# A change to a kernel

A Trainium2 kernel in Tile for eight cores. Each change is traced through the code before it is run; then its result is given, and at the end why.

## The inputs

From the reference program:

~~~python
D_MODEL = 1024
BATCH = 1
SEQ = 512
DEPTH = 1
CHUNK = 64
Q_BLOCK = 128
EPS = 1e-6
H_A = 4
DH_A = 64
W_A = H_A * 2 * DH_A
H_B = 8
DH_B = 64
W_B = H_B * DH_B
H_I = 4
D_I = 64
TOPK_MAX = 256
N_MEM = 256
H_X = 4
DH_X = D_MODEL // H_X
N_GROUPS = 4
EXP_PER_GROUP = 8
N_EXPERTS = N_GROUPS * EXP_PER_GROUP
TOP_K_INNER = 2
D_EXPERT = 512
MOE_BLOCK = 256
IN_WIDTHS = (H_A * 2 * DH_A, H_A * 2 * DH_A, H_A * 2 * DH_A, H_B * DH_B, DH_B, DH_B, H_I * D_I, D_I, H_I)
D_IN = sum(IN_WIDTHS)
IN_SPLITS = tuple(sum(IN_WIDTHS[:i + 1]) for i in range(len(IN_WIDTHS) - 1))
kernel_name = "hybrid_diff_dsa_hiermoe_block"
_drawn_inputs = setup_float32
def setup_float32(seed: int = 0) -> dict:
    key = jax.random.key(0)
    ks = jax.random.split(key, 32)
    def nrm(k, shape, scale):
        return jax.random.normal(k, shape, jnp.float32) * scale
    def gain(k, shape):
        return 1.0 + 0.02 * jax.random.normal(k, shape, jnp.float32)
    L, D = DEPTH, D_MODEL
    return {
        "x": nrm(ks[0], (BATCH, SEQ, D), 1.0),
        "mem": nrm(ks[1], (BATCH, N_MEM, D), 1.0),
        "mix_norm": gain(ks[2], (L, D)),
        "w_in": nrm(ks[3], (L, D, D_IN), D ** -0.5),
        "lam_q1": nrm(ks[4], (L, DH_A), 0.1),
        "lam_k1": nrm(ks[5], (L, DH_A), 0.1),
        "lam_q2": nrm(ks[6], (L, DH_A), 0.1),
        "lam_k2": nrm(ks[7], (L, DH_A), 0.1),
        "diff_subln": gain(ks[8], (L, 2 * DH_A)),
        "w_branch_a": nrm(ks[9], (L, W_A, D), W_A ** -0.5),
        "w_branch_b": nrm(ks[10], (L, W_B, D), W_B ** -0.5),
        "w_gate": nrm(ks[11], (L, D, 2 * D), D ** -0.5),
        "b_gate": nrm(ks[12], (L, 2 * D), 0.02),
        "w_out": nrm(ks[13], (L, D, D), D ** -0.5),
        "cross_norm": gain(ks[14], (L, D)),
        "mem_norm": gain(ks[15], (L, D)),
        "w_cq": nrm(ks[16], (L, D, D), D ** -0.5),
        "w_ckv": nrm(ks[17], (L, D, 2 * D), D ** -0.5),
        "w_co": nrm(ks[18], (L, D, D), D ** -0.5),
        "ffn_norm": gain(ks[19], (L, D)),
        "w_group": nrm(ks[20], (L, D, N_GROUPS), D ** -0.5),
        "b_group": nrm(ks[21], (L, N_GROUPS), 0.01),
        "w_router": nrm(ks[22], (L, D, N_EXPERTS), D ** -0.5),
        "b_router": nrm(ks[23], (L, N_EXPERTS), 0.01),
        "w1": nrm(ks[24], (L, N_EXPERTS, D, D_EXPERT), D ** -0.5),
        "w3": nrm(ks[25], (L, N_EXPERTS, D, D_EXPERT), D ** -0.5),
        "w2": nrm(ks[26], (L, N_EXPERTS, D_EXPERT, D), D_EXPERT ** -0.5),
        "final_norm": gain(ks[27], (D,)),
    }
def setup_float32(seed=0):
    import zlib
    import numpy as np
    out = dict(_drawn_inputs(seed))
    spreads = {}
    factors = {'lam_q2': 2.759,
     'b_gate': 4.429,
     'cross_norm': 6.169,
     'mem_norm': 8.0,
     'b_group': 56.736,
     'b_router': 33.808,
     'final_norm': 9.706,
     'ffn_norm': 8.0}
    for name, (base, spread) in spreads.items():
        noise = np.random.default_rng([zlib.crc32(name.encode()), seed]).standard_normal(out[name].shape)
        drawn = base * np.exp(spread * noise) if base else spread * noise
        out[name] = __import__('jax').numpy.asarray(drawn.astype(out[name].dtype))
    for name, factor in factors.items():
        out[name] = (out[name] * factor).astype(out[name].dtype)
    return out
def setup_inputs():
    return {k: jnp.asarray(v).astype(jnp.bfloat16) for k, v in setup_float32(0).items()}
~~~

## The kernel

This version passes the check below. Parts that the changes do not touch are left out, as marked.

~~~python
import numpy as np
from concourse import mybir
import concourse.bass as bass
from concourse.alu_op_type import AluOpType as A
BF = mybir.dt.bfloat16
F32 = mybir.dt.float32
F16 = mybir.dt.float16
AF = mybir.ActivationFunctionType
AX = mybir.AxisListType
GROUPS = [list(range(8))]
CORES = ("core_a", "core_b", "hbm")
NEG = -30000.0
def input_shard_spec():
    return {
        "w1": (None, CORES, None, None),
        "w3": (None, CORES, None, None),
        "w2": (None, CORES, None, None),
    }
def _tables():
# ... lines 20 to 26 left out
    onl = np.repeat((p < 64).astype(np.float32)[:, None], 128, 1)
# ... lines 28 to 30 left out
        for hf in range(2)
    ]
    c16 = np.concatenate(
        [eye] + [s.astype(np.float32) for s in sels] + [tri, onl, np.repeat(np.repeat(np.arange(1, 65), 2)[None], 128, 0)], 1
    ).astype(np.float16)
    tab = np.zeros((8, 128, 768 + 1280 + 256), np.float16)
    for c in range(8):
        h, par = c // 2, c % 2
        sl = 2.0 ** (-2.0 * (h + 1))
        off = 0
        for t, K in enumerate((256, 512)):
            chunk = 4 * t + par + 2 * (p // 64)
            tok = 64 * chunk + p % 64
            k = np.arange(K)
            b = -sl * np.abs(tok[:, None] - k[None]) + np.where(chunk[:, None] >= k[None] // 64, 0.0, NEG)
            tab[c, :, off : off + K] = b
            off += K
        sl = 2.0 ** (-(c + 1.0))
        for i in range(4):
            K = 128 * (i + 1)
            tok = 128 * i + p
            tab[c, :, off : off + K] = -sl * np.abs(tok[:, None] - np.arange(K)[None])
            off += K
        key = (p // 64)[:, None] * 256 + np.arange(256)[None]
        tab[c, :, off:] = np.where(key // 64 <= c, 0.0, NEG)
    return eye, c32, c16, tab
ENDS = {
    "eye": 99, "c16": 99, "c32": 99, "ones": 99, "identb": 99, "mhalf": 99, "vcol": 99, "wrt32": 10, "gfrow": 99,
    "brow": 99, "vrow": 4, "wrt": 8, "x_sb": 0, "xod": 7, "win": 4, "tab": 6, "lamv": 4, "subl": 4, "mem_sb": 4,
    "wkv": 4, "wkh": 4, "wkl": 4, "memT": 4, "wg": 6, "wa": 8, "wb": 8, "wo": 8, "xgh": 6, "xgl": 6, "rb": 6,
# ... lines 61 to 69 stand in the diff
LIMIT = 212800
DOUBLE = {"sg"}
class Alloc:
    def __init__(self, pool):
        self.pool, self.phase, self.live, self.seen, self.top = pool, 0, [], {}, 0
    def tile(self, shape, dt, name, tag=None, end=None):
        key = tag or name
        sz = int(np.prod(shape[1:])) * (4 if dt == F32 else 2)
        sz = (sz + 31) // 32 * 32
        nb = 2 if key in DOUBLE else 1
        ent = self.seen.get(key)
        if ent is None or ent["end"] < self.phase:
            if end is None:
                end = ENDS.get(key, 99 if sz <= 256 else self.phase)
            assert end >= self.phase, name
            offs = []
            for _ in range(nb):
                busy = sorted((o, o + z) for o, z, e in self.live if e >= self.phase)
                if key in TOP:
                    off = LIMIT - sz
                    for a, b in sorted(busy, key=lambda t: -t[1]):
                        if b <= off:
                            break
                        off = min(off, a - sz)
                else:
                    off = 0 if sz <= 256 else 6144
                    for a, b in busy:
                        if a >= off + sz:
                            break
                        off = max(off, b)
                self.live.append((off, sz, end))
                offs.append(off)
                self.top = max(self.top, off + sz)
            ent = self.seen[key] = {"end": end, "offs": offs, "n": 0, "sz": sz}
        assert sz <= ent["sz"], name
        off = ent["offs"][ent["n"] % nb]
        ent["n"] += 1
        return self.pool.tile(shape, dt, name=name, tag=f"{key}_{off}_{self.phase}", offset=off)
def kernel(tc, ins, outs):
    nc = tc.nc
    V, S, G, T, SY = nc.vector, nc.scalar, nc.gpsimd, nc.tensor, nc.sync
# ... lines 111 to 122 left out
    sb = tc.sbuf_pool(name="sb", bufs=1)
    pp = tc.psum_pool(name="pp", bufs=8)
    with sb as sb, pp as pp, tc.manual_schedule():
        fp = wp = Alloc(sb)
        def ps_tile(dt=F32, name="ps"):
            return pp.tile([128, 512 if dt == F32 else 1024], dt, name=name, tag="ps")
# ... lines 129 to 131 left out
        for i in range(4):
            SY.dma_start(out=x_sb[:, i, :], in_=xr[:, i, :])
        eye = fp.tile([128, 128], F32, name="eye")
        S.dma_start(out=eye[:], in_=eye_d[:, :])
# ... lines 136 to 146 left out
        S.dma_start(out=vrow[0:8, :], in_=ins["mix_norm"][0].rearrange("(k p) -> k p", p=128))
        ident = eye[:]
        S.preload_act_table(AF.Exp)
        for j, nm in enumerate(["mem_norm", "cross_norm", "ffn_norm"]):
            S.dma_start(out=vrow[8 * j + 8 : 8 * j + 16, :], in_=ins[nm][0].rearrange("(k p) -> k p", p=128))
        S.dma_start(out=vrow[32:48, :], in_=ins["b_gate"][0].rearrange("(k p) -> k p", p=128))
        KBc, VBc, QI, KI, WI, QBc, QD, KD, VD = 0, 64, 128, 384, 448, 452, 516, 644, 772
        win = wp.tile([128, 8, 900], BF, name="win")
        def wslice(col, dst, n):
            SY.dma_start(
                out=win[:, :, dst : dst + n], in_=kp(w_in[0, :, col if not isinstance(col, int) else slice(col, col + n)])
            )
        for j in range(2):
            SY.dma_start(
# ... lines 161 to 163 left out
        tab = fp.tile([128, 2304], F16, name="tab")
        SY.dma_start(
# ... lines 166 to 170 left out
        SY.dma_start(out=tab[:, 0:2048], in_=tab_d[bass.ds(pid, 1), :, 0:2048].rearrange("a p f -> (a p) f"))
        c16 = fp.tile([128, 1024], F16, name="c16")
        SY.dma_start(out=c16[:], in_=c16_d[:, :])
# ... lines 174 to 177 left out
        SY.dma_start(out=c32[:], in_=c32_d[:, :])
        m1c, m2c, swp = [c32[:, 128 * j : 128 * j + 128] for j in range(3)]
        wkv = wp.tile([128, 8, 256], BF, name="wkv")
        for j in range(2):
            SY.dma_start(
# ... lines 183 to 185 left out
        SY.dma_start(out=mem_sb[:], in_=ins["mem"][0].rearrange("(i p) d -> p i d", p=128))
        def load_w(name, src, K, N, pieces=4, gate=None):
            t = wp.tile([128, K, N], BF, name=name)
            sr = kp(src)
            for j in range(pieces):
                n = K // pieces
                after(SY.dma_start(out=t[:, j * n : j * n + n, :], in_=sr[:, j * n : j * n + n, :]), gate)
            return t
        lamv = fp.tile([128, 4, 64], BF, name="lamv")
        for j, nm in enumerate(["lam_q1", "lam_k1", "lam_q2", "lam_k2"]):
# ... lines 196 to 206 left out
        identb = fp.tile([128, 128], BF, name="identb")
        V.tensor_copy(out=identb[:], in_=ident)
        vcol = fp.tile([128, 48], F32, name="vcol")
        gmix, gmem, gcr, gff, bg = vcol[:, 0:8], vcol[:, 8:16], vcol[:, 16:24], vcol[:, 24:32], vcol[:, 32:48]
        def rstd(ss, n, dim, name):
            r = fp.tile([128, n], F32, name=name)
            V.tensor_scalar(out=r[:], in0=ss, scalar1=1.0 / dim, scalar2=1e-6, op0=A.mult, op1=A.add)
            G.tensor_tensor(out=r[:], in0=r[:], in1=mhalf[:, 0:n], op=A.pow)
            return r
        junk = fp.tile([128, 2, 1024], BF, name="junk")
        ss = fp.tile([128, 8], F32, name="ss")
        for i in range(2):
            S.activation(out=junk[:, 0, :], in_=x_sb[:, i, :], func=AF.Square, accum_out=ss[:, i : i + 1])
        V.tensor_tensor_reduce(
# ... lines 221 to 226 left out
            op1=A.add,
            accum_out=ss[:, 2:3],
        )
        pst = [ps_tile(BF) for _ in range(4)]
        for i in range(4):
            for k in range(8):
                c0 = 512 * (k // 4) + 128 * i
                T.transpose(pst[k % 4][:, c0 : c0 + 128], x_sb[:, i, 128 * k : 128 * k + 128], identb[:])
        ps = ps_tile(BF)
        T.transpose(ps[:, 0:8], vrow[0:8, :], identb[0:8, 0:8])
        V.tensor_copy(out=vcol[:, 0:8], in_=ps[:, 0:8])
# ... lines 238 to 245 left out
        S.activation(out=junk[:, 0, :], in_=x_sb[:, 3, :], func=AF.Square, accum_out=ss[:, 3:4])
# ... lines 247 to 253 left out
        rs = rstd(ss[:, 0:4], 4, 1024, "rs")
        fp.phase = 1
        xo = [fp.tile([128, 8, 64], BF, name=f"xo{hl}", end=1) for hl in range(2)]
# ... lines 257 to 259 left out
        for k in range(8):
            for hl in range(2):
                for h in range(2):
                    for r, c in enumerate((KI, QBc)):
# ... lines 264 to 270 left out
        ps = ps_tile(BF)
        T.transpose(ps[:, 0:48], vrow[:], identb[0:48, 0:48])
        S.copy(out=vcol[:, 8:48], in_=ps[:, 8:48])
        cz = tab[:, 2048:2304]
        isc = fp.tile([128, 256], F32, name="isc")
        V.tensor_scalar(out=isc[:], in0=cz, scalar1=1e30, scalar2=None, op0=A.mult)
# ... lines 277 to 280 left out
        ps = ps_tile()
# ... lines 282 to 284 left out
        S.copy(out=qi[:], in_=ps[:, 0:128])
# ... lines 286 to 296 left out
        ps = ps_tile()
# ... lines 298 to 300 left out
        V.tensor_copy(out=wi[:], in_=ps[:, 0:4])
# ... lines 302 to 304 left out
        ps = ps_tile()
# ... lines 306 to 309 left out
        for r in range(2):
            rl = fp.tile([128, 512], F32, name=f"rl{r}")
            S.activation(out=rl[:], in_=psr[r][:], func=AF.Relu)
            for m in range(2):
                V.scalar_tensor_tensor(
# ... lines 315 to 319 left out
                    op1=A.add,
                )
        S.copy(out=rb[:], in_=ps[:])
        for kh in range(2):
            sl = slice(64 * kh, 64 * kh + 64)
            V.tensor_tensor(out=isc[sl, :], in0=isc[sl, :], in1=rb[sl, 256 * kh : 256 * kh + 256], op=A.mult)
        kbvs = fp.tile([128, 64], F32, name="kbvs")
        g_kb = V.tensor_tensor(out=kbvs[:], in0=pskb[:, 0:64], in1=rb[:, bass.ds(pid * 64, 64)], op=A.mult)
        kbva = fp.tile([128, 8, 64], F32, name="kbva")
        kctx = tc.collective(replica_groups=GROUPS, shared_outs=[kbva[:]], sems=1)
        kcc = kctx.__enter__()
        (krv,) = kcc.sems
        kinc = kcc.remote_dma_broadcast_einops(kbva[:], kbvs[:], remote_sem=krv, repeat="R p f -> S p R f")
        wkf = fp.tile([128, 8, 256], F32, name="wkf", end=4)
# ... lines 334 to 336 left out
        for j in range(2):
            sl = slice(4 * j, 4 * j + 4)
            G.tensor_tensor(
                out=wkf[:, sl, :], in0=wkv[:, sl, :], in1=gmem[:, sl].unsqueeze(2).to_broadcast([128, 4, 256]), op=A.mult
            )
        def wk_split(j):
            sl = slice(4 * j, 4 * j + 4)
            S.copy(out=wkh[:, sl, :], in_=wkf[:, sl, :])
            G.tensor_tensor(out=wkl[:, sl, :], in0=wkf[:, sl, :], in1=wkh[:, sl, :], op=A.subtract)
        wg = wp.tile([128, 8, 256], BF, name="wg")
        for a in range(2):
            after(
                SY.dma_start(
# ... lines 350 to 358 left out
        for r in range(2):
            SY.dma_start(out=xod[64 * r : 64 * r + 64, :], in_=ins["x"][0, bass.ds(pid * 64, 64), :])
        brow = fp.tile([128, 36], BF, name="brow")
        SY.dma_start(out=brow[:, 0:4], in_=ins["b_group"][0].partition_broadcast(128))
        SY.dma_start(out=brow[:, 4:36], in_=ins["b_router"][0].partition_broadcast(128))
        wrt = fp.tile([128, 8, 36], BF, name="wrt")
        SY.dma_start(out=wrt[:, :, 0:4], in_=kp(ins["w_group"][0]))
        SY.dma_start(out=wrt[:, :, 4:36], in_=kp(ins["w_router"][0]))
        gfrow = fp.tile([128, 2, 512], BF, name="gfrow")
        for r in range(2):
            for j, v in enumerate((ins["ffn_norm"][0, 512 * r : 512 * r + 512], ins["final_norm"][512 * r : 512 * r + 512])):
                SY.dma_start(out=gfrow[64 * r : 64 * r + 64, j, :], in_=v.partition_broadcast(64))
        wcq = load_w("wcq", ins["w_cq"][0], 8, 1024, gate=g_kb)
        fp.phase = 2
# ... lines 373 to 385 left out
        S.activation(out=cz2[:], in_=cz, func=AF.Identity, bias=negc[:])
        fp.phase = 3
# ... lines 388 to 390 left out
        for j in range(2):
            V.tensor_tensor_reduce(
# ... lines 393 to 398 left out
                op1=A.add,
                accum_out=ls[:, j : j + 1],
            )
        le = fp.tile([128, 2], F32, name="le")
        S.activation(out=le[:], in_=ls[:], func=AF.Exp)
        sub32 = fp.tile([128, 128], F32, name="sub32")
        S.activation(out=sub32[:], in_=subl[:], func=AF.Identity, scale=0.8)
# ... lines 406 to 411 left out
        ps = ps_tile()
        mm8(ps[:], wcol(KD, 128), lambda k, hl: xg[hl][:, k, :])
        kd = fp.tile([128, 512], F32, name="kd")
        S.copy(out=kd[:], in_=ps[:])
# ... lines 416 to 421 left out
        ps = ps_tile()
        mm8(ps[:, 0:256], wcol(QD, 128), lambda k, hl: own(xg[hl][:, k, :]))
        qd = fp.tile([128, 256], F32, name="qd")
        S.activation(out=qd[:], in_=ps[:, 0:256], func=AF.Identity, scale=0.125)
# ... lines 426 to 438 left out
        for kq in range(2):
            p_ = ps_tile(BF)
            for k in range(4):
                for i in range(2):
                    c0 = 256 * k + 128 * i
                    T.transpose(
                        p_[:, c0 : c0 + 128], mem_sb[:, i, 512 * kq + 128 * k : 512 * kq + 128 * k + 128], identb[:]
# ... lines 446 to 450 left out
        V.tensor_tensor(out=nlam[:], in0=le[:, 1:2], in1=le[:, 0:1], op=A.subtract)
        V.tensor_scalar(out=nlam[:], in0=nlam[:], scalar1=-0.2, scalar2=None, op0=A.add)
        qf = fp.tile([128, 512], F32, name="qf", end=4)
        qst = fp.tile([128, 512], F16, name="qst")
        qh2 = fp.tile([128, 512], F16, name="qh2", end=4)
        G.tensor_tensor(out=qf[64:128, :], in0=qraw[64:128, :], in1=rb[64:128, :], op=A.mult)
        g_exp = [None]
        def softmax_e(p_, K, name):
# ... lines 459 to 462 left out
            g_exp[0] = S.activation(out=e[:, 0:K], in_=p_[:, 0:K], func=AF.Exp, bias=nm[:], accum_out=s[:])
            return e, s
        dsc = []
        for t in range(2):
            K = 256 * (t + 1)
            pm = [ps_tile(), ps_tile()]
            for m in range(2):
                mr = slice(64 * m, 64 * m + 64)
# ... lines 471 to 477 left out
        S.activation(out=junk[:, 0, :], in_=mem_sb[:, 0, :], func=AF.Square, accum_out=ss[:, 5 : 6])
        S.activation(out=junk[:, 1, :], in_=mem_sb[:, 1, :], func=AF.Square, accum_out=ss[:, 6 : 7])
        fp.phase = 4
# ... lines 481 to 491 left out
        for t in range(2):
# ... lines 493 to 499 left out
            V.scalar_tensor_tensor(
                out=e0[:, 0:K], in0=e1[:, 0:K], scalar=rho[:], in1=e0[:, 0:K], op0=A.mult, op1=A.add
# ... lines 502 to 514 left out
        rm = rstd(ss[:, 5:7], 2, 1024, "rm")
        yas = fp.tile([128, 8, 2, 64], F16, name="yas")
        ybs = fp.tile([128, 8, 2, 64], F16, name="ybs")
        yst = []
        for t in range(2):
# ... lines 520 to 528 left out
            S.activation(out=ysq[:], in_=o_[:, 0:128], func=AF.Square, scale=r0[:], accum_out=yss[:])
            yst.append((o_, r0, yss))
        rounds(1)
        fp.phase = 5
        yrs = []
        for t in range(2):
            yr = rstd(yst[t][2][:], 1, 128, f"yr{t}")
# ... lines 536 to 546 left out
        kvh = fp.tile([128, 2, 256], F16, name="kvh")
        kvf = fp.tile([128, 256], F32, name="kvf", end=8)
# ... lines 549 to 555 left out
        S.copy(out=kvh[:, 0, :], in_=kvf[:])
        G.tensor_tensor(out=kvh[:, 1, :], in0=kvf[:], in1=kvh[:, 0, :], op=A.subtract)
        rmb = fp.tile([128, 256], F32, name="rmb")
        S.copy(out=rmb[:], in_=psk[:, 256:512])
        S.copy(out=kvs[:], in_=psk[:, 0:256])
        G.tensor_tensor(out=kvs[:], in0=kvs[:], in1=rmb[:], op=A.mult)
        gat0 = fp.tile([128, 8, 64], F32, name="gat0")
        yar = fp.tile([128, 8, 128], F16, name="yar")
        kcc.wait_inc(krv, kinc, acquire=[kbva[:]])
        kctx.__exit__(None, None, None)
        kva = fp.tile([128, 8, 256], F32, name="kva")
        vva = fp.tile([128, 8, 2, 256], F16, name="vva")
        kb2 = fp.tile([128, 512], F16, name="kb2")
        kbl = fp.tile([64, 512], F16, name="kbl")
# ... lines 570 to 574 left out
        ps = ps_tile()
# ... lines 576 to 589 left out
        for t in range(2):
# ... lines 591 to 601 left out
            yf = fp.tile([128, 128], F32, name=f"yf{t}", end=6)
# ... lines 603 to 606 left out
        fp.phase = 6
# ... lines 608 to 632 left out
        ps = ps_tile()
# ... lines 634 to 637 left out
        V.tensor_tensor(out=mn[:, 0:127], in0=ps[:, 126::-1], in1=srt[:, 0:127], op=A.min)
        V.tensor_tensor(out=mn[:, 127:128], in0=ps[:, 127:128], in1=srt[:, 127:128], op=A.max)
        tk = fp.tile([128, 1], F32, name="tk")
        V.tensor_reduce(out=tk[:], in_=mn[:], axis=AX.X, op=A.max)
# ... lines 642 to 644 left out
        V.tensor_scalar(
            out=gt[:], in0=isc[:], scalar1=tk[:], scalar2=0.0, op0=A.is_gt, op1=A.add, accum_out=cnt[:, 0:1]
        )
        V.tensor_scalar(
            out=eq[:], in0=isc[:], scalar1=tk[:], scalar2=0.0, op0=A.is_equal, op1=A.add, accum_out=cnt[:, 1:2]
        )
        psl = ps_tile()
        T.matmul(psl[:, 0:1], m1c, cnt[:, 0:1], start=True, stop=False)
        T.matmul(psl[:, 0:1], m2c, cnt[:, 1:2], start=False, stop=True)
        cum = fp.tile([128, 256], F32, name="cum")
        V.tensor_tensor_scan(out=cum[:], data0=on256[:], data1=eq[:], initial=0.0, op0=A.mult, op1=A.add)
        V.scalar_tensor_tensor(out=gt[:], in0=gt[:], scalar=-NEG, in1=cz2[:], op0=A.mult, op1=A.add)
        lim = fp.tile([128, 1], F32, name="lim")
        V.tensor_scalar(out=lim[:], in0=psl[:, 0:1], scalar1=-1.0, scalar2=128.0, op0=A.mult, op1=A.add)
        V.scalar_tensor_tensor(out=eq[:], in0=cum[:], scalar=lim[:], in1=eq[:], op0=A.is_le, op1=A.mult)
        mk = fp.tile([128, 256], F16, name="mk")
        V.scalar_tensor_tensor(out=mk[:], in0=eq[:], scalar=-NEG, in1=gt[:], op0=A.mult, op1=A.add)
        mka = fp.tile([128, 8, 256], F16, name="mka")
# ... lines 663 to 666 left out
        yar = fp.tile([128, 8, 128], F16, name="yar")
        kva = fp.tile([128, 8, 256], F32, name="kva")
        vva = fp.tile([128, 8, 2, 256], F16, name="vva")
        with tc.collective(
            replica_groups=GROUPS, shared_outs=[mka[:], yar[:], gat0[:], kva[:], vva[:]], sems=2
        ) as cc:
            rvm, rv = cc.sems
            incm = cc.remote_dma_broadcast_einops(mka[:], mk[:], remote_sem=rvm, repeat="R p f -> S p R f")
            inc = cc.remote_dma_broadcast_einops(kva[:], kvs[:], remote_sem=rv, repeat="R p f -> S p R f")
            inc += cc.remote_dma_broadcast_einops(
                vva[:].rearrange("p s a f -> p s (a f)"),
                kvh[:].rearrange("p a f -> p (a f)"),
                remote_sem=rv,
                repeat="R p f -> S p R f",
# ... lines 681 to 688 left out
            cc.wait_inc(rvm, incm, acquire=[mka[:]])
            inc += cc.remote_dma_broadcast_einops(
                yar[:], yas[:].rearrange("p s a t -> p s (a t)"), remote_sem=rv, rearrange="R p S f -> S p R f"
            )
            inc += cc.remote_dma_broadcast_einops(gat0[:], ga0[:], remote_sem=rv, rearrange="R p S f -> S p R f")
            cc.wait_inc(rv, inc, acquire=[yar[:], gat0[:], kva[:], vva[:]])
        wco = wp.tile([128, 8, 1024], BF, name="wco")
        def load_co(j0, j1, gate):
            after(SY.dma_start(out=wco[:, j0:j1, :], in_=kp(ins["w_co"][0])[:, j0:j1, :]), gate)
# ... lines 698 to 716 left out
        xoT = fp.tile([128, 8, 64], F32, name="xoT")
        pxo = ps_tile(BF)
        for k in range(8):
            T.transpose(pxo[:, 128 * k : 128 * k + 128], xod[:, 128 * k : 128 * k + 128], identb[:])
# ... lines 721 to 726 left out
        def sp_T(idx):
            n = 128 * sum(i + 1 for i in idx)
            p_ = ps_tile()
            eT = fp.tile([128, 512], F32, name=f"eTb{idx[0]}", end=6)
# ... lines 731 to 760 left out
        S.copy(out=xoT[:], in_=pxo[:].rearrange("p (k t) -> p k t", k=8)[:, :, 0:64])
        yac = fp.tile([128, 4, 128], F16, name="yac")
        V.tensor_copy(
            out=yac[:],
            in_=yar[:].rearrange("p (h q) f -> p h q f", q=2)[:, :, bass.ds(par, 1), :].rearrange(
# ... lines 766 to 772 left out
        fp.phase = 7
        scr = fp.tile([128, 1], F32, name="scr")
        ybr = fp.tile([128, 8, 128], F16, name="ybr")
        gat1 = fp.tile([128, 8, 64], F32, name="gat1")
        with tc.collective(replica_groups=GROUPS, shared_outs=[ybr[:], gat1[:]], sems=2) as cc:
            rv, rv1 = cc.sems
            inc = cc.remote_dma_broadcast_einops(
                ybr[:], ybs[:].rearrange("p s a t -> p s (a t)"), remote_sem=rv, rearrange="R p S f -> S p R f"
            )
            load_co(2, 3, G.memset(scr[:], 0.0))
            cc.wait_inc(rv, inc, acquire=[ybr[:]])
            inc1 = cc.remote_dma_broadcast_einops(gat1[:], ga1[:], remote_sem=rv1, rearrange="R p S f -> S p R f")
            cc.wait_inc(rv1, inc1, acquire=[gat1[:]])
        fp.phase = 8
        PC = ((0, 2), (2, 5), (5, 8))
        def wmm(W, K, act, kfirst=0, oc=PC):
            tl = [ps_tile() for _ in oc]
            where = [(j, ct - c0) for j, (c0, c1) in enumerate(oc) for ct in range(c0, c1)]
# ... lines 791 to 794 left out
            for n, (k, ct, hl) in enumerate(mms):
# ... lines 796 to 808 left out
        def splits(name, halves):
            tl = []
            for j, (c0, c1) in enumerate(PC):
                src = halves(j)
                h = fp.tile([128, c1 - c0, 64], F16, name=f"{name}h{j}", end=fp.phase)
                l = fp.tile([128, c1 - c0, 64], F16, name=f"{name}l{j}", end=fp.phase)
# ... lines 815 to 818 left out
        ybc = fp.tile([128, 4, 128], F16, name="ybc")
        for r in range(2):
            g_y = V.tensor_copy(
                out=ybc[64 * r : 64 * r + 64, :, :], in_=ybr[64 * r : 64 * r + 64, r::2, :]
            )
        pa = wmm(wa, 4, lambda k, hl: yac[:, k, 64 * hl : 64 * hl + 64])
        ma = fp.tile([128, 8, 64], F32, name="ma")
        for j in range(3):
            V.scalar_tensor_tensor(
                out=hv(ma, j), in0=hv(gat0, j), scalar=1.0, in1=pv(pa, j), op0=A.add, op1=A.mult
            )
        wrt32 = fp.tile([128, 8, 36], F32, name="wrt32")
        S.copy(out=wrt32[:], in_=wrt[:])
        pb = wmm(wb, 4, lambda k, hl: ybc[:, k, 64 * hl : 64 * hl + 64])
        load_co(3, 5, g_y)
        load_co(5, 8, g_y)
        w1 = wp.tile([128, 4, 8, 512], BF, name="w1")
        w3 = wp.tile([128, 4, 8, 512], BF, name="w3")
        def load_e(e, which, gate):
            for t_, nm in which:
                sr = kp(ins[nm][0, e])
                n = 4 if nm != "w2" else 2
                for j in range(2):
                    after(SY.dma_start(out=t_[:, e, n * j : n * j + n, :], in_=sr[:, n * j : n * j + n, :]), gate)
        for e in range(3):
            load_e(e, ((w1, "w1"), (w3, "w3")), g_y)
        after(SY.dma_start(out=w1[:, 3, 0:4, :], in_=kp(ins["w1"][0, 3])[:, 0:4, :]), g_y)
        mgd = fp.tile([128, 8, 64], F32, name="mgd")
        def merged(j):
            V.scalar_tensor_tensor(
                out=hv(mgd, j), in0=hv(gat1, j), scalar=1.0, in1=pv(pb, j), op0=A.add, op1=A.mult
            )
            V.tensor_tensor(out=hv(mgd, j), in0=hv(mgd, j), in1=hv(ma, j), op=A.add)
            return hv(mgd, j)
        ph = wmm(wo, 8, splits("mg", merged), 5)
        h1 = fp.tile([128, 8, 64], F32, name="h1")
        hg = fp.tile([128, 8, 64], F32, name="hg")
        def normed(j):
            V.scalar_tensor_tensor(
                out=hv(h1, j), in0=pv(ph, j), scalar=0.5, in1=hv(xoT, j), op0=A.mult, op1=A.add
            )
            V.tensor_tensor(
                out=hv(hg, j),
                in0=hv(h1, j),
# ... lines 863 to 866 left out
        pq = wmm(wcq, 8, splits("hg", normed), 5, ((0, 4), (4, 8)))
        sq = fp.tile([128, 8, 64], F32, name="sq")
        S.activation(out=sq[:], in_=h1[:], func=AF.Square)
        sd = fp.tile([128, 2, 64], F32, name="sd")
        V.tensor_reduce(out=sd[:, 0, :], in_=sq[:].rearrange("p k t -> p t k"), axis=AX.X, op=A.add)
        V.tensor_copy(out=sd[:, 1, :], in_=sd[:, 0, :])
        p_ = ps_tile()
        T.matmul(p_[:, 0:1], sd[:].rearrange("p a t -> p (a t)"), ones[:, 0:1], start=True, stop=True)
        fp.phase = 9
        qxs = fp.tile([128, 8, 64], F32, name="qxs")
        S.copy(out=qxs[:, 0:4, :], in_=pv(pq, 0, ((0, 4), (4, 8))))
        V.tensor_copy(out=qxs[:, 4:8, :], in_=pv(pq, 1, ((0, 4), (4, 8))))
        r1 = rstd(p_[:, 0:1], 1, 1024, "r1")
        rq = fp.tile([128, 1], F32, name="rq")
        V.tensor_scalar(out=rq[:], in0=r1[:], scalar1=0.0625, scalar2=None, op0=A.mult)
        pT = fp.tile([128, 2, 2, 2, 128], F16, name="pT")
        cs = []
        for a in range(2):
            ps = ps_tile()
            for kk in range(2):
                for r in range(2):
                    ct = 2 * (2 * a + r) + kk
                    T.matmul(
                        ps[64 * r : 64 * r + 64, 0:256], qxs[:, ct, :], kva[:, ct, 0:256], start=kk == 0, stop=kk == 1
# ... lines 891 to 894 left out
        for a in range(2):
# ... lines 896 to 899 left out
            e = fp.tile([128, 256], F32, name=f"ex{a}", end=9)
            s = fp.tile([128, 1], F32, name=f"sx{a}")
            S.activation(out=e[:], in_=ps[:, 0:256], func=AF.Exp, bias=nm[:], scale=rq[:], accum_out=s[:])
# ... lines 903 to 907 left out
        for a in range(2):
# ... lines 909 to 912 left out
            pa_ = [pT[:, a, hl].rearrange("p m t -> p (m t)") for hl in range(2)]
# ... lines 914 to 916 left out
        where = [(j, ct - c0) for j, (c0, c1) in enumerate(PC) for ct in range(c0, c1)]
        for ct in range(8):
            hd = ct // 2
            for mt in range(2):
                for vh, ph_ in ((0, 0), (0, 1), (1, 0)):
                    T.matmul(
                        po[where[ct][0]][:, 64 * where[ct][1] : 64 * where[ct][1] + 64],
                        vva[:, ct, vh, 128 * mt : 128 * mt + 128],
                        pT[:, hd // 2, ph_, mt, 64 * (hd % 2) : 64 * (hd % 2) + 64],
                        start=mt + vh + ph_ == 0,
                        stop=mt == 1 and vh == 1,
                    )
        pc = wmm(wco, 8, splits("ox", lambda j: pv(po, j)), 5)
        h2 = fp.tile([128, 8, 64], F32, name="h2")
        hgd = fp.tile([128, 8, 64], F32, name="hgd", end=10)
        def hgd_piece(j):
            V.tensor_tensor(
                out=hv(hgd, j),
                in0=hv(h2, j),
                in1=gff[:, PC[j][0] : PC[j][1]].unsqueeze(2).to_broadcast([128, PC[j][1] - PC[j][0], 64]),
                op=A.mult,
            )
        for j in range(3):
            V.tensor_tensor(out=hv(h2, j), in0=pv(pc, j), in1=hv(h1, j), op=A.add)
            if j < 2:
                hgd_piece(j)
        fp.phase = 10
        ph2 = [ps_tile(), ps_tile()]
        for ct in (0, 4, 1, 5, 2, 6, 3, 7):
            hb, q = ct // 4, ct % 4
            T.transpose(
                ph2[q // 2][64 * hb : 64 * hb + 64, 128 * (q % 2) : 128 * (q % 2) + 128], h2[:, ct, :], ident
            )
        hgd_piece(2)
        x2s = fp.tile([128, 512], BF, name="x2s")
        hq = fp.tile([128, 512], F32, name="hq")
        hs = fp.tile([128, 2], F32, name="hs")
        for h in range(2):
            sl, sr = slice(256 * h, 256 * h + 256), slice(256 - 256 * h, 512 - 256 * h)
            S.activation(out=hq[:, sl], in_=ph2[h][:, 0:256], func=AF.Square, accum_out=hs[:, h : h + 1])
# ... lines 957 to 963 stand in the diff
        inc = cc.remote_dma_broadcast_einops(x2r[:], x2s[:], remote_sem=rv, repeat="R p f -> S p R f")
        h2r = fp.tile([128, 512], F32, name="h2r")
        pr2 = ps_tile()
        plg = ps_tile()
        def logits(k0, k1):
            for k in range(k0, k1):
                for r in range(2):
                    T.matmul(
                        plg[64 * r : 64 * r + 64, 0:36], hgd[:, k, :], wrt32[:, k, :], start=k == 0, stop=k == 7
                    )
        logits(0, 5)
        for h in range(2):
            T.matmul(pr2[:, 0:1], m1c, hs[:, h : h + 1], start=h == 0, stop=h == 1)
        r2 = rstd(pr2[:, 0:1], 1, 1024, "r2")
        logits(5, 8)
        lg = fp.tile([128, 36], F32, name="lg")
        V.scalar_tensor_tensor(out=lg[:], in0=plg[:, 0:36], scalar=r2[:], in1=brow[:], op0=A.mult, op1=A.add)
        ngm = fp.tile([128, 1], F32, name="ngm")
        V.tensor_reduce(out=ngm[:], in_=lg[:, 0:4], axis=AX.X, op=A.max, negate=True)
        ge = fp.tile([128, 4], F32, name="ge")
        gsum = fp.tile([128, 1], F32, name="gsum")
        S.activation(out=ge[:], in_=lg[:, 0:4], func=AF.Exp, bias=ngm[:], accum_out=gsum[:])
        ohm = fp.tile([128, 4], F32, name="ohm")
        V.tensor_scalar(out=ohm[:], in0=lg[:, 0:4], scalar1=ngm[:], scalar2=0.0, op0=A.add, op1=A.is_lt)
        elm = fp.tile([128, 32], F32, name="elm")
        V.scalar_tensor_tensor(
            out=elm[:].rearrange("p (g e) -> p g e", g=4),
            in0=ohm[:].unsqueeze(2).to_broadcast([128, 4, 8]),
            scalar=-1e30,
            in1=lg[:, 4:36].rearrange("p (g e) -> p g e", g=4),
            op0=A.mult,
            op1=A.add,
        )
        t8 = fp.tile([128, 8], F32, name="t8")
        V.max(out=t8[:], in_=elm[:])
        mms = fp.tile([128, 32], F16, name="mms")
        V.tensor_scalar(out=mms[:], in0=elm[:], scalar1=t8[:, 1:2], scalar2=None, op0=A.is_ge)
        inc += cc.remote_dma_broadcast_einops(mmr[:], mms[:], remote_sem=rv, repeat="R p f -> S p R f")
        g_x2 = G.memset(scr[:], 0.0)
        after(SY.dma_start(out=w1[:, 3, 4:8, :], in_=kp(ins["w1"][0, 3])[:, 4:8, :]), g_x2)
        nt1 = fp.tile([128, 1], F32, name="nt1")
        V.tensor_scalar(out=nt1[:], in0=t8[:, 0:1], scalar1=-1.0, scalar2=None, op0=A.mult)
        ew = fp.tile([128, 32], F32, name="ew")
        S.activation(out=ew[:], in_=elm[:], func=AF.Exp, bias=nt1[:])
        den = fp.tile([128, 1], F32, name="den")
        V.scalar_tensor_tensor(
            out=ew[:], in0=elm[:], scalar=t8[:, 1:2], in1=ew[:], op0=A.is_ge, op1=A.mult, accum_out=den[:]
        )
        V.tensor_tensor(out=den[:], in0=den[:], in1=gsum[:], op=A.mult)
        V.reciprocal(out=den[:], in_=den[:])
        gts = fp.tile([128, 33], F32, name="gts")
        S.copy(out=gts[:, 32:33], in_=r2[:])
        V.tensor_scalar(out=gts[:, 0:32], in0=ew[:], scalar1=den[:], scalar2=None, op0=A.mult)
        incg = cc.remote_dma_broadcast_einops(gtr[:], gts[:], remote_sem=rvg, repeat="R p f -> S p R f")
        cc.wait_inc(rv, inc, acquire=[x2r[:], mmr[:]])
        cc.wait_inc(rvg, incg, acquire=[gtr[:]])
        cctx.__exit__(None, None, None)
        for h in range(2):
            S.copy(out=h2r[:, 256 * h : 256 * h + 256], in_=ph2[h][:, 0:256])
        S.preload_act_table(AF.Silu)
        warm(12)
        fp.phase = 11
        own4 = bass.ds(pid * 4, 4)
        ps = ps_tile()
        pf = ps[:, 0:32].rearrange("p (s e) -> p s e", e=4)
        T.matmul(pf, tri, mmr[:, :, own4], start=True, stop=False)
        for j in range(1, 8):
            T.matmul(pf[:, j:8, :], onl, mmr[:, 0 : 8 - j, own4], start=False, stop=j == 7)
        pos = fp.tile([128, 8, 4], F16, name="pos")
        g_x = V.tensor_tensor(out=pos[:], in0=pf, in1=mmr[:, :, own4], op=A.mult)
        w2 = wp.tile([128, 4, 4, 1024], BF, name="w2")
        for e in (0, 1):
            load_e(e, ((w2, "w2"),), g_x)
        load_e(3, ((w3, "w3"),), g_x)
        for e in (2, 3):
# ... lines 1039 to 1054 stand in the diff
        def expert_round(first):
            for half in range(2):
                sl = slice(4 * half, 4 * half + 4)
                for pr in range(2):
                    V.tensor_tensor(
                        out=P[:, sl, pr],
                        in0=iot2.unsqueeze(1).to_broadcast([128, 4, 64, 2]),
                        in1=pos[:, sl, 2 * pr : 2 * pr + 2].unsqueeze(2).to_broadcast([128, 4, 64, 2]),
                        op=A.is_equal,
                    )
            if first:
                warm(5)
            for kq in range(4):
                pg = [ps_tile(), ps_tile()]
                for s in range(8):
                    for hb in range(2):
                        T.matmul(
                            pg[hb][:, 0:256],
                            x2r[64 * hb : 64 * hb + 64, s, 128 * kq : 128 * kq + 128],
                            P[64 * hb : 64 * hb + 64, s].rearrange("p a c e -> p (a c e)"),
                            start=s == 0,
                            stop=s == 7,
                        )
                if kq == 0 and first:
                    V.tensor_copy(out=gl[:], in_=gtr[:, :, own4])
                    V.tensor_copy(out=r2h[:], in_=gtr[:, :, 32])
                    V.tensor_tensor(out=r2h[64:128, :], in0=gtr[64:128, :, 32], in1=r2h[64:128, :], op=A.subtract)
                if kq == 0:
                    prb = ps_tile()
                    for s in range(8):
                        T.matmul(
                            prb[:, 0:256],
                            r2h[:, s : s + 1].to_broadcast([128, 128]),
                            P[:, s].rearrange("p a c e -> p (a c e)"),
# ... lines 1089 to 1091 left out
                    S.copy(out=rbs[:], in_=prb[:, 0:256])
                for hb in range(2):
                    V.tensor_tensor(out=xe[:, kq + 4 * hb, :], in0=pg[hb][:, 0:256], in1=rbs[:], op=A.mult)
            if first:
                pcn = ps_tile()
                for s in range(8):
                    T.matmul(pcn[:, 0:32], onl, mmr[:, s, :], start=s == 0, stop=s == 7)
                V.tensor_reduce(out=cmax[:], in_=pcn[:, 0:32], axis=AX.X, op=A.max)
                V.tensor_copy(out=cint[:], in_=cmax[:])
            for pr in range(2):
                G.tensor_tensor(
                    out=Pg[:, :, pr],
                    in0=P[:, :, pr],
# ... lines 1105 to 1107 left out
            def pgt():
                for pr in range(2):
                    ps = ps_tile(BF)
                    for s in range(8):
                        for r in range(2):
                            T.transpose(
                                ps[64 * r : 64 * r + 64, 64 * s : 64 * s + 64],
                                Pg[0:64, s, pr, :, r],
                                identb[0:64, 0:64],
                            )
                    V.tensor_copy(out=PgT[:, pr].rearrange("p s t -> p (s t)"), in_=ps[:, 0:512])
            for pr in range(2):
                for r in range(2):
                    e = 2 * pr + r
                    ps = ps_tile()
                    for wi_, W in enumerate((w1, w3)):
                        for ft in range(4):
                            c0 = 256 * wi_ + 64 * ft
                            for k in (0, 4, 1, 5, 2, 6, 3, 7):
                                T.matmul(
                                    ps[:, c0 : c0 + 64],
                                    W[:, e, k, 128 * ft : 128 * ft + 128],
                                    xe[:, k, 128 * pr + r : 128 * pr + 128 : 2],
# ... lines 1131 to 1135 left out
                    V.tensor_tensor(
                        out=hbt[:, e].rearrange("p f c -> p (f c)"), in0=sg[:], in1=ps[:, 256:512], op=A.mult
# ... lines 1138 to 1140 left out
                for c0, n in ((0, 512), (512, 512)) if pr == 0 else ((0, 256), (512, 256), (256, 256), (768, 256)):
                    ps = ps_tile()
                    for ft in range(4):
                        for r in range(2):
                            e = 2 * pr + r
                            T.matmul(
                                ps[64 * r : 64 * r + 64, 0:n],
                                hbt[:, e, ft, :],
                                w2[:, e, ft, c0 : c0 + n],
                                start=ft == 0,
                                stop=ft == 3,
                            )
                    (S.copy if c0 >= 512 else V.tensor_copy)(out=ye[:, pr, c0 : c0 + n], in_=ps[:, 0:n])
            for h in range(2):
                for s in range(0, 8, 2):
                    ps = ps_tile()
                    for q in range(2):
                        for pr in range(2):
                            for dh in range(2):
                                c0 = 512 * dh + 256 * h
                                T.matmul(
                                    ps[64 * dh : 64 * dh + 64, 256 * q : 256 * q + 256],
                                    PgT[:, pr, s + q, :],
                                    ye[:, pr, c0 : c0 + 256],
                                    start=pr == 0,
                                    stop=pr == 1,
                                )
                    dst = ysd[h][:, s : s + 2, :].rearrange("p s f -> p (s f)")
                    if not first:
                        V.tensor_tensor(out=dst, in0=ps[:], in1=dst, op=A.add)
                    elif s % 4:
                        S.copy(out=dst, in_=ps[:])
                    else:
                        V.tensor_copy(out=dst, in_=ps[:])
        expert_round(True)
# ... lines 1176 to 1182 stand in the diff
                cc.remote_dma_broadcast_einops(yrv[h][:], ysd[h][:], remote_sem=cc.sems[h], rearrange="R p S f -> S p R f")
                for h in range(2)
# ... lines 1185 to 1191 stand in the diff
                V.tensor_scalar(out=pos[:], in0=pos[:], scalar1=-64.0, scalar2=None, op0=A.add)
                expert_round(False)
            with tc.collective(replica_groups=GROUPS, shared_outs=[y[:] for y in yrx], sems=1) as cc:
                inc = 0
                for h in range(2):
                    inc += cc.remote_dma_broadcast_einops(
# ... lines 1198 to 1241 stand in the diff
~~~

## The check

Each version is built for the chip and then run in the instruction-level simulator with its race detector on. The run must end, and the outputs must be finite and agree with the reference within bounds. A version can fail by a data race, a semaphore race, a deadlock, NaN or inf, wrong values, a read of memory that it has not written, or a refusal by the build. The simulator fills memory that was never written with NaN and refuses most reads of bytes that still belong to an earlier tile. Tile gives a tile its slot at its first write; tiles of one tag take their slots in the order in which the code first writes them, while other ready work may be reordered; a deadlock over slots is found when the kernel is built.

## Change 1, to the kernel above

~~~diff
--- before.py
+++ after.py
@@ -61,9 +61,9 @@
     "kiT": 1, "qi": 1, "rl0": 1, "rl1": 1, "isc": 6, "cur": 6, "srt": 6, "mn": 6, "eq": 6, "gt": 6, "on256": 6,
     "cum": 6, "cz2": 6, "mk": 6, "mka": 6, "kd": 4, "qd": 4, "vd": 4, "kbvs": 6, "kbva": 6, "kb2": 6, "qraw": 4, "gzp": 6, "vb": 6,
     "qb": 6, "yas": 7, "ybs": 7, "junk": 4, "sub32": 5, "kvs": 8, "kvh": 8, "kva": 9, "vva": 9, "gas0": 7, "gas1": 7, "gat0": 8,
-    "gat1": 8, "yar": 8, "yac": 8, "xoT": 8, "pxo": 6, "wcq": 9, "wco": 9, "w1": 13, "w3": 13, "w2": 13, "ybr": 8, "ybc": 8,
-    "h1": 9, "h2": 10, "h2r": 14, "gts": 10, "x2r": 13, "P": 13, "Pg": 13, "xe": 13, "ye": 13, "PgT": 13, "ysd": 13,
-    "yrv": 14, "h3": 14, "hbt": 13, "qxs": 9, "pT": 9, "ma": 8, "y0": 5, "y1": 5, "ed00": 5, "ed01": 5, "ed10": 5,
+    "gat1": 8, "yar": 8, "yac": 8, "xoT": 8, "pxo": 6, "wcq": 9, "wco": 9, "w1": 14, "w3": 14, "w2": 14, "ybr": 8, "ybc": 8,
+    "h1": 9, "h2": 10, "h2r": 14, "gts": 10, "x2r": 14, "P": 14, "Pg": 14, "xe": 14, "ye": 14, "PgT": 14, "ysd": 14,
+    "yrv": 14, "h3": 14, "hbt": 14, "qxs": 9, "pT": 9, "ma": 8, "y0": 5, "y1": 5, "ed00": 5, "ed01": 5, "ed10": 5,
     "ed11": 5, "eTd0": 5, "eTd1": 5, "ysq0": 5, "ysq1": 5, "qst": 6, "kbl": 6, "rmb": 8, "kvf": 8, "wz": 99, "gz0": 6, "gz1": 6,
 }
 TOP = {"yar", "gat0", "wrt", "xoT", "gfrow", "ones", "eye", "identb", "wa", "wb", "wo", "wcq", "wco", "kva", "vva", "w1", "w3", "w2", "c16", "c32", "wrt32"}
@@ -957,7 +957,7 @@
             V.tensor_tensor(out=x2s[:, sr], in0=ph2[1 - h][:, 0:256], in1=gfrow[:, 0, sr], op=A.mult)
         x2r = fp.tile([128, 8, 512], BF, name="x2r")
         gtr = fp.tile([128, 8, 33], F32, name="gtr", end=11)
-        mmr = fp.tile([128, 8, 32], F16, name="mmr", end=13)
+        mmr = fp.tile([128, 8, 32], F16, name="mmr", end=14)
         cctx = tc.collective(replica_groups=GROUPS, shared_outs=[x2r[:], mmr[:], gtr[:]], sems=2)
         cc = cctx.__enter__()
         rv, rvg = cc.sems
@@ -1039,16 +1039,15 @@
             load_e(e, ((w2, "w2"),), g_x)
         gl = fp.tile([128, 8, 4], F32, name="gl")
         r2h = fp.tile([128, 8], BF, name="r2h")
-        V.tensor_scalar(out=pos[:], in0=pos[:], scalar1=128.0, scalar2=None, op0=A.add)
         P = fp.tile([128, 8, 2, 64, 2], BF, name="P")
         Pg = fp.tile([128, 8, 2, 64, 2], BF, name="Pg")
-        rbs = fp.tile([128, 256], F32, name="rbs", end=13)
+        rbs = fp.tile([128, 256], F32, name="rbs", end=14)
         xe = fp.tile([128, 8, 256], BF, name="xe")
         fp.phase = 12
         hbt = fp.tile([128, 4, 4, 64], BF, name="hbt")
         ye = fp.tile([128, 2, 1024], BF, name="ye")
         PgT = fp.tile([128, 2, 8, 64], BF, name="PgT")
-        ysd = [fp.tile([128, 8, 256], BF, name=f"ysd{h}", end=13) for h in range(2)]
+        ysd = [fp.tile([128, 8, 256], BF, name=f"ysd{h}", end=14) for h in range(2)]
         cmax = fp.tile([128, 1], F32, name="cmax")
         cint = fp.tile([128, 1], mybir.dt.int32, name="cint")
         iot2 = iot.rearrange("p (c e) -> p c e", e=2)
@@ -1176,7 +1175,6 @@
         fp.phase = 13
         yrv = [fp.tile([128, 8, 256], BF, name=f"yrv{h}", end=14) for h in range(2)]
         yrx = [fp.tile([128, 8, 256], BF, name=f"yrx{h}", end=14) for h in range(2)]
-        most = nc.values_load(cint[0:1, 0:1], min_val=0, max_val=512)
         warm(5)
         with tc.collective(replica_groups=GROUPS, shared_outs=[y[:] for y in yrv], sems=2) as cc:
             incs = [
@@ -1185,7 +1183,46 @@
             ]
             for h in range(2):
                 cc.wait_inc(cc.sems[h], incs[h], acquire=[yrv[h][:]])
-        with tc.If(most > 0):
+        fp.phase = 14
+        h3 = fp.tile([128, 512], F32, name="h3")
+        hsq = fp.tile([128, 512], F32, name="hsq")
+        hss = fp.tile([128, 2], F32, name="hss")
+        fo = [fp.tile([128, 256], BF, name=f"fo{h}", end=14) for h in range(2)]
+        fin = [fp.tile([128, 8, 256], BF, name=f"fin{h}", end=14) for h in range(2)]
+        halves = [slice(0, 256), slice(256, 512)]
+        def total(y, base):
+            for h, sl in enumerate(halves):
+                ps = ps_tile()
+                for s in range(8):
+                    T.matmul(ps[:, 0:256], identb[:], y[h][:, s, :], start=s == 0, stop=s == 7)
+                V.tensor_tensor(out=h3[:, sl], in0=ps[:, 0:256], in1=base[:, sl], op=A.add)
+                S.activation(out=hsq[:, sl], in_=h3[:, sl], func=AF.Square, accum_out=hss[:, h : h + 1])
+        def finish(name):
+            ps = ps_tile()
+            for h in range(2):
+                T.matmul(ps[:, 0:1], m1c, hss[:, h : h + 1], start=h == 0, stop=h == 1)
+            r3 = rstd(ps[:, 0:1], 1, 1024, name)
+            for h, sl in enumerate(halves):
+                V.scalar_tensor_tensor(
+                    out=fo[h][:], in0=h3[:, sl], scalar=r3[:], in1=gfrow[:, 1, sl], op0=A.mult, op1=A.mult
+                )
+            with tc.collective(replica_groups=GROUPS, shared_outs=[f[:] for f in fin], sems=2) as cc:
+                incs = [
+                    cc.remote_dma_broadcast_einops(fin[h][:], fo[h][:], remote_sem=cc.sems[h], repeat="R p f -> S p R f")
+                    for h in range(2)
+                ]
+                for h in range(2):
+                    cc.wait_inc(cc.sems[h], incs[h], acquire=[fin[h][:]])
+            for h, sl in enumerate(halves):
+                for r in range(2):
+                    (SY if r else S).dma_start(
+                        out=out[0].rearrange("(s t) (r f) -> r t s f", t=64, r=2)[r][:, :, sl],
+                        in_=fin[h][64 * r : 64 * r + 64, :, :],
+                    )
+        total(yrv, h2r)
+        finish("r3")
+        most = nc.values_load(cint[0:1, 0:1], min_val=0, max_val=512)
+        with tc.If(most > 64):
             for h in range(2):
                 V.memset(ysd[h][:], 0.0)
             with tc.For_i(1, 8, 1):
@@ -1198,44 +1235,5 @@
                         yrx[h][:], ysd[h][:], remote_sem=cc.sems[0], rearrange="R p S f -> S p R f"
                     )
                 cc.wait_inc(cc.sems[0], inc, acquire=[y[:] for y in yrx])
-            for h in range(2):
-                sl = slice(256 * h, 256 * h + 256)
-                ps = ps_tile()
-                for s in range(8):
-                    T.matmul(ps[:, 0:256], identb[:], yrx[h][:, s, :], start=s == 0, stop=s == 7)
-                V.tensor_tensor(out=h2r[:, sl], in0=ps[:, 0:256], in1=h2r[:, sl], op=A.add)
-        fp.phase = 14
-        h3 = fp.tile([128, 512], F32, name="h3")
-        hsq = fp.tile([128, 512], F32, name="hsq")
-        hss = fp.tile([128, 2], F32, name="hss")
-        for h in range(2):
-            sl = slice(256 * h, 256 * h + 256)
-            ps = ps_tile()
-            for s in range(8):
-                T.matmul(ps[:, 0:256], identb[:], yrv[h][:, s, :], start=s == 0, stop=s == 7)
-            V.tensor_tensor(out=h3[:, sl], in0=ps[:, 0:256], in1=h2r[:, sl], op=A.add)
-            S.activation(out=hsq[:, sl], in_=h3[:, sl], func=AF.Square, accum_out=hss[:, h : h + 1])
-        ps = ps_tile()
-        for h in range(2):
-            T.matmul(ps[:, 0:1], m1c, hss[:, h : h + 1], start=h == 0, stop=h == 1)
-        r3 = rstd(ps[:, 0:1], 1, 1024, "r3")
-        fo = [fp.tile([128, 256], BF, name=f"fo{h}", end=14) for h in range(2)]
-        fin = [fp.tile([128, 8, 256], BF, name=f"fin{h}", end=14) for h in range(2)]
-        for h in range(2):
-            sl = slice(256 * h, 256 * h + 256)
-            V.scalar_tensor_tensor(
-                out=fo[h][:], in0=h3[:, sl], scalar=r3[:], in1=gfrow[:, 1, sl], op0=A.mult, op1=A.mult
-            )
-        with tc.collective(replica_groups=GROUPS, shared_outs=[f[:] for f in fin], sems=2) as cc:
-            incs = [
-                cc.remote_dma_broadcast_einops(fin[h][:], fo[h][:], remote_sem=cc.sems[h], repeat="R p f -> S p R f")
-                for h in range(2)
-            ]
-            for h in range(2):
-                cc.wait_inc(cc.sems[h], incs[h], acquire=[fin[h][:]])
-        for h in range(2):
-            for r in range(2):
-                (SY if r else S).dma_start(
-                    out=out[0].rearrange("(s t) (r f) -> r t s f", t=64, r=2)[r][:, :, 256 * h : 256 * h + 256],
-                    in_=fin[h][64 * r : 64 * r + 64, :, :],
-                )
+            total(yrx, h3)
+            finish("r3x")
~~~

### Trace

1. The hunks, in the order of the diff.
   - ENDS: `w1`, `w3`, `w2`, `x2r`, `P`, `Pg`, `xe`, `ye`, `PgT`, `ysd`, `hbt` go from end 13 to end 14.
   - `mmr`: explicit end 13 becomes 14.
   - The line adding 128.0 to `pos` is removed; `rbs` and `ysd0`/`ysd1` get end 14.
   - `most = nc.values_load(...)` leaves its place before `warm(5)`.
   - Phase 14 now starts before the branch. `h3`, `hsq`, `hss`, `fo`, `fin` are created there; `total` and `finish` are defined, called once, then `most` is loaded and the test becomes `most > 64`.
   - In the branch, the `h2r` update is replaced by `total(yrx, h3)` and `finish("r3x")`. The old tail after the branch is gone.

2. Lifetimes in the branch. `expert_round(False)` is now traced in phase 14. Its printed operands are `P`, `Pg`, `xe`, `hbt`, `ye`, `PgT`, `ysd`, `x2r`, `rbs`, `w1`, `w3`, `w2` (all 14), `identb` (99), and `iot`, whose definition is in the left-out lines. `pos` is 8*4*2 = 64 bytes, `gl` 128 bytes, `r2h` 16 bytes: `99 if sz <= 256` keeps them. `mmr` and `gtr` are read only under `first`. `sg` is allocated in left-out lines; it is no ENDS key, so if it goes through `fp.tile` with tag `sg`, the entry of phase 12 has `ent["end"] < self.phase` and a fresh pair is placed among tiles live in phase 14. No printed operand of the loop is dead to the allocator.

3. Do `h3`, `hsq`, `fo`, `fin` land on anything the loop still needs? `busy` takes every entry with `e >= self.phase`. With ends at 14 the weights and round tiles are all busy, as are `yrv`, `yrx`, `h2r`. Had the ends stayed 13, the new phase-14 tiles could have been put over tiles that the loop still uses; the raised ends close that. Allocation in phases up to 13 is unchanged, because an end of 13 or 14 is equally busy there.

4. Space in phase 14, bytes per partition. Weights 3 * 32768 = 98304. `x2r` 8192, `P` and `Pg` 8192, `xe` and `ye` 8192, `PgT` and `hbt` 4096, `ysd` 8192, `yrv` 8192, `yrx` 8192: 151552 so far. `h2r` 2048, `rbs` 1024, `mmr` 512, `h3` and `hsq` 4096, `fo` 1024, `fin` 8192, an `sg` pair of about 2048: 170496. Adding the 6144 low region and a few KiB of constants gives near 183000, against `LIMIT = 212800`. About 29 KiB remain and the largest new piece is 4096, so fragmentation is no serious threat.

5. Which slots does the first round serve? `pos` is the running count times the mask, and `iot` carries `np.arange(1, 65)` repeated twice. Before the change the first round compared count+128 with 1..64 and matched nothing; loop trips i=1, 2, 3 saw count+64, count, count-64. Now the first round matches counts 1..64. Trip 1 uses count-64 (65..128), trip 4 count-256 (257..320), trip 7 count-448 (449..512). Eight windows cover 512 tokens. An unselected entry is 0, then -64 and lower, and never matches. F16 holds these integers exactly. Could a shift be lost when the branch is not taken? No: `pos` is then not read again.

6. Is `most > 64` the right threshold? `pcn` sums `onl` times `mmr[:, s, :]` over s=0..7; `onl` has ones on rows p < 64, so each of the 512 tokens counts once for each of 32 experts. `cmax` is the maximum. At 64 every count fits the first window; at 65 trip 1 is needed. The test is strict in the right direction.

7. Do all eight cores take the same side? `mmr` is a broadcast of every core's `mms` to all, acquired by `cc.wait_inc(rv, inc, acquire=[x2r[:], mmr[:]])`, and `pcn` reads all 32 columns rather than `own4`. The value is equal everywhere, so no core enters the branch's collectives alone. `cint` is written under `first` and has 4 bytes, hence end 99; the later `values_load` finds it intact.

8. Values without the branch. `total(yrv, h2r)` forms h2r + sum over s of `yrv`, by eight matmuls with `start=s == 0` into a separate `ps` tile per half. `finish("r3")` sums `hss` through `m1c`, scales, broadcasts and stores. This is the old tail with the same operands. The first round fills `ysd` by copies rather than zeros plus adds. The result is complete when no count passes 64.

9. Values with the branch. `V.memset(ysd[h][:], 0.0)` clears what was already summed, the loop adds the remaining windows, and `total(yrx, h3)` adds them onto `h3`, which already holds h2r plus the first round. Nothing is counted twice. `in1=base[:, sl]` and `out=h3[:, sl]` name the same range element for element; `in0` is the only PSUM tensor, which respects the Trainium skill's rule (PSUM) of at most one PSUM tensor input per VectorE instruction. In `rstd`, GpSimd touches only the SBUF tile `r` and `mhalf`.

10. Rewrites of `hsq`, `hss`, `fo`, `h3` in the branch. Their earlier readers are engine instructions and, for `fo`, the outgoing remote DMA. These are accesses of the same tile objects, so dependency tracking orders them; `ysd` follows the same pattern, sent and then cleared by `memset`.

11. `fin` is now a shared output twice. Can a peer write `fin` while this core's first output DMAs still read it? The second `tc.collective(... shared_outs=[f[:] for f in fin] ...)` declares the tile again, and peers wait for a collective's ready signals. The readiness of `fin` as an output has to follow its local readers, the four `dma_start` calls with `in_=fin[h][64 * r : ...]`. Different cores may be far apart in time, but the signal is per destination core, so a fast peer does not overrun a slow one.

12. `out` is written twice. The Trainium skill's DMA page says two DMAs on one queue or engine are not ordered, only the completion semaphore orders them. Is there one? The second store reads `fin` after `cc.wait_inc(cc.sems[h], ...)`; those increments need peers' writes, which need this core's readiness, which needs completion of the first stores that read `fin`. On that page full completion means the data has landed. Thus each first store has landed before any second store is issued, even if DRAM itself is not tracked. This chain rests on step 11.

13. Semaphores. Each collective receives its own `cc.sems`; the branch now has one with `sems=1` followed by one with `sems=2`, each waited for its full count before leaving. `finish` keeps a separate `incs` per semaphore, so no wait can be met by the other half's increments. The removed tail's `wait_inc` calls reappear inside `finish`.

14. PSUM slots. `total` takes one `ps` per half, read by VectorE before reuse, and `finish` one more. At most a few of the eight slots are held, and no tile in `total` or `finish` waits on a later one. The local name `halves` does not disturb `splits`, whose own parameter has that name.

15. Weighing. Lifetimes, arithmetic, thresholds and branch agreement close on printed lines. The riskiest new access is the second remote write of `fin` together with the second store to `out`; the repeated `shared_outs=[f[:] for f in fin]` and the `wait_inc` with `acquire=[fin[h][:]]` close it. What remains is builder behaviour for a store and a second collective inside a branch, for which no printed line shows a fault. The expected result is a pass.

Verdict before the run: it passes the check (chance of passing: 83 in 100).

### Result

The version passed the check.

## Why change 1 passed

A near version deadlocked:

~~~text
concourse.bass_interp.DeadlockException: Deadlock detected!
Tile h3_2508 (needed by I-2524, InstTensorTensor from kernel.py::1199) is waiting for a slot of tag 'h3_6144_14' of pool 'sb' (bufs=1); live tiles on the bytes of that tag's free slots: hbt_1921, rbs_1919.
If tiles on the same bytes must be live at the same time, give one of them other bytes, for example with offset= or a larger ring window.
Core 0, ins I-2525, InstActivation from kernel.py::1200 deadlocked waiting for instruction I-2524, InstTensorTensor from kernel.py::1199 to complete in instruction I-2525
[cut]
~~~

From that version to this one (the hunks that bear on the fault; 2 others are left out):

~~~diff
--- before.py
+++ after.py
@@ -62,7 +62,7 @@
     "cum": 6, "cz2": 6, "mk": 6, "mka": 6, "kd": 4, "qd": 4, "vd": 4, "kbvs": 6, "kbva": 6, "kb2": 6, "qraw": 4, "gzp": 6, "vb": 6,
     "qb": 6, "yas": 7, "ybs": 7, "junk": 4, "sub32": 5, "kvs": 8, "kvh": 8, "kva": 9, "vva": 9, "gas0": 7, "gas1": 7, "gat0": 8,
-    "gat1": 8, "yar": 8, "yac": 8, "xoT": 8, "pxo": 6, "wcq": 9, "wco": 9, "w1": 13, "w3": 13, "w2": 13, "ybr": 8, "ybc": 8,
-    "h1": 9, "h2": 10, "h2r": 14, "gts": 10, "x2r": 13, "P": 13, "Pg": 13, "xe": 13, "ye": 13, "PgT": 13, "ysd": 13,
-    "yrv": 14, "h3": 14, "hbt": 13, "qxs": 9, "pT": 9, "ma": 8, "y0": 5, "y1": 5, "ed00": 5, "ed01": 5, "ed10": 5,
+    "gat1": 8, "yar": 8, "yac": 8, "xoT": 8, "pxo": 6, "wcq": 9, "wco": 9, "w1": 14, "w3": 14, "w2": 14, "ybr": 8, "ybc": 8,
+    "h1": 9, "h2": 10, "h2r": 14, "gts": 10, "x2r": 14, "P": 14, "Pg": 14, "xe": 14, "ye": 14, "PgT": 14, "ysd": 14,
+    "yrv": 14, "h3": 14, "hbt": 14, "qxs": 9, "pT": 9, "ma": 8, "y0": 5, "y1": 5, "ed00": 5, "ed01": 5, "ed10": 5,
     "ed11": 5, "eTd0": 5, "eTd1": 5, "ysq0": 5, "ysq1": 5, "qst": 6, "kbl": 6, "rmb": 8, "kvf": 8, "wz": 99, "gz0": 6, "gz1": 6,
 }
@@ -1040,8 +1040,7 @@
         gl = fp.tile([128, 8, 4], F32, name="gl")
         r2h = fp.tile([128, 8], BF, name="r2h")
-        V.tensor_scalar(out=pos[:], in0=pos[:], scalar1=128.0, scalar2=None, op0=A.add)
         P = fp.tile([128, 8, 2, 64, 2], BF, name="P")
         Pg = fp.tile([128, 8, 2, 64, 2], BF, name="Pg")
-        rbs = fp.tile([128, 256], F32, name="rbs", end=13)
+        rbs = fp.tile([128, 256], F32, name="rbs", end=14)
         xe = fp.tile([128, 8, 256], BF, name="xe")
         fp.phase = 12
@@ -1049,5 +1048,5 @@
         ye = fp.tile([128, 2, 1024], BF, name="ye")
         PgT = fp.tile([128, 2, 8, 64], BF, name="PgT")
-        ysd = [fp.tile([128, 8, 256], BF, name=f"ysd{h}", end=13) for h in range(2)]
+        ysd = [fp.tile([128, 8, 256], BF, name=f"ysd{h}", end=14) for h in range(2)]
         cmax = fp.tile([128, 1], F32, name="cmax")
         cint = fp.tile([128, 1], mybir.dt.int32, name="cint")
~~~

The change moves `h3`, `hsq`, `fo` and `fin` ahead of a branch that still calls `expert_round(False)`. `Alloc` treats bytes as taken only if `e >= self.phase`, so with `fp.phase = 14` anything ending at 13 is offered to them, although the branch still uses it.

The near version's message shows this: `h3_2508` waits for tag `h3_6144_14`, whose bytes `hbt_1921` and `rbs_1919` still hold. The loop still uses both (`out=hbt[:, e]`, `S.copy(out=rbs[:], ...)`), so they could not be released before `h3`'s first write in `total(yrv, h2r)`, which the code places ahead of the branch. The first add waited, and `I-2525` waited on `I-2524`.

Here `"hbt": 14` in `ENDS` and `end=14` on `rbs` keep those bytes busy in phase 14, so `h3` gets others. The same raise covers the other round tiles and weights and `ysd`; which of those would have collided next is not run.

The starting kernel also had ends of 13, but its `h3` was created after the `If`, when the loop's last use was past.

The deciding rule comes from `Alloc`'s code and the message. The near version deadlocked over slots, so it gave no program for a chip.

The trace in hindsight. The forecast was right. Steps 2 and 3 decided it: every printed loop operand is kept through phase 14.

Step 3 has the mechanism, but it does not name the collision that came: the tile that collided was `h3`, with `hbt` and `rbs`, and `rbs` is protected by its own `end=14`, not by `ENDS`.

Step 13 is false in "each waited for its full count before leaving": `cc.wait_inc` by default only declares the count, and later uses of the acquired buffers wait.

The byte sum of 170496 recounts correctly. `sg` in step 2 rested on left-out lines, and steps 11 and 12 on builder behaviour for ready signals. The pass settles these for the checker as far as the run reached them; whether it took the branch is not shown.

To carry over. When a tail is moved ahead of a branch that reuses earlier tiles, check that every earlier tile the branch touches has an end phase at least as late as the phase in which the moved tiles are allocated, including ends given at the `tile` call.
